# A change to a kernel

A Trainium2 kernel in raw Bass. Each change is traced through the code before it is run; then its result is given, and at the end why.

## The inputs

From the reference program:

~~~python
D_MODEL = 1024
BATCH = 1
SEQ = 512
DEPTH = 2
DEC_BATCH = 1
DEC_SEQ = 64
PAST_LEN = 1024
CHUNK = 64
N_MIXERS = 2
N_A = (DEPTH + 1) // 2
N_B = DEPTH // 2
SGU_CHUNK = 128
D_SGU = 2 * D_MODEL
SGU_GROUP_DIM = 128
SGU_GROUPS = D_SGU // SGU_GROUP_DIM
N_HEADS = 16
Q_LORA = 384
KV_LORA = 256
NOPE_DIM = 64
ROPE_DIM = 32
V_DIM = 64
QK_DIM = NOPE_DIM + ROPE_DIM
ATTN_SCALE = 1.0 / math.sqrt(QK_DIM)
ROPE_BASE = 10000.0
Q_BLOCK = 128
D_FF = 4 * D_MODEL
EPS = 1e-6
NEG_INF = -1e30
kernel_name = 'streaming_sgu_mla_hybrid_step'
_drawn_inputs = setup_inputs
def setup_inputs(seed: int = 0) -> dict:
    key = jax.random.key(seed)
    ks = jax.random.split(key, 24)
    def nrm(k, shape, scale):
        return jax.random.normal(k, shape, jnp.float32) * scale
    def gain(k, shape):
        return 1.0 + 0.1 * jax.random.normal(k, shape, jnp.float32)
    return {
        'x_prompt': nrm(ks[0], (BATCH, SEQ, D_MODEL), 1.0),
        'x_sample': nrm(ks[1], (DEC_BATCH, DEC_SEQ, D_MODEL), 1.0),
        'cache_kv_latent': nrm(ks[2], (N_B, DEC_BATCH, PAST_LEN, KV_LORA), 1.0),
        'cache_k_rope': nrm(ks[3], (N_B, DEC_BATCH, PAST_LEN, ROPE_DIM), 1.0),
        'mix_norm_g': gain(ks[4], (DEPTH, D_MODEL)),
        'mlp_norm_g': gain(ks[5], (DEPTH, D_MODEL)),
        'sgu_w_in': nrm(ks[6], (N_A, D_MODEL, 2 * D_SGU), D_MODEL ** -0.5),
        'sgu_norm_g': gain(ks[7], (N_A, D_SGU)),
        'sgu_w_s': nrm(ks[8], (N_A, SGU_GROUPS, SGU_CHUNK, SGU_CHUNK), 0.5 * SGU_CHUNK ** -0.5),
        'sgu_b_s': gain(ks[9], (N_A, SGU_GROUPS, SGU_CHUNK)),
        'sgu_w_out': nrm(ks[10], (N_A, D_SGU, D_MODEL), D_SGU ** -0.5),
        'mla_w_in': nrm(ks[11], (N_B, D_MODEL, Q_LORA + KV_LORA + ROPE_DIM), D_MODEL ** -0.5),
        'mla_q_norm_g': gain(ks[12], (N_B, Q_LORA)),
        'mla_kv_norm_g': gain(ks[13], (N_B, KV_LORA)),
        'mla_w_uq': nrm(ks[14], (N_B, Q_LORA, N_HEADS * QK_DIM), Q_LORA ** -0.5),
        'mla_w_ukv': nrm(ks[15], (N_B, KV_LORA, N_HEADS * (NOPE_DIM + V_DIM)), KV_LORA ** -0.5),
        'mla_q_nope_g': gain(ks[16], (N_B, NOPE_DIM)),
        'mla_q_rope_g': gain(ks[17], (N_B, ROPE_DIM)),
        'mla_k_nope_g': gain(ks[18], (N_B, NOPE_DIM)),
        'mla_k_rope_g': gain(ks[19], (N_B, ROPE_DIM)),
        'mla_w_o': nrm(ks[20], (N_B, N_HEADS * V_DIM, D_MODEL), (N_HEADS * V_DIM) ** -0.5),
        'mlp_w_up': nrm(ks[21], (DEPTH, D_MODEL, D_FF), D_MODEL ** -0.5),
        'mlp_w_down': nrm(ks[22], (DEPTH, D_FF, D_MODEL), D_FF ** -0.5),
    }
def setup_inputs(seed=0):
    import zlib
    import numpy as np
    out = dict(_drawn_inputs(seed))
    spreads = {}
    factors = {'cache_k_rope': 3.539,
     'mla_q_norm_g': 8.0,
     'mla_q_nope_g': 8.0,
     'mla_q_rope_g': 8.0,
     'mla_k_nope_g': 8.0}
    for name, (base, spread) in spreads.items():
        noise = np.random.default_rng([zlib.crc32(name.encode()), seed]).standard_normal(out[name].shape)
        drawn = base * np.exp(spread * noise) if base else spread * noise
        out[name] = jnp.asarray(drawn.astype(out[name].dtype))
    for name, factor in factors.items():
        out[name] = (out[name] * factor).astype(out[name].dtype)
    return out
~~~

## The kernel

This version passes the check below. Parts that the changes do not touch are left out, as marked.

~~~python
from contextlib import ExitStack
import numpy as np
import concourse.bass as bass
from concourse import mybir
F32 = mybir.dt.float32
F32R = mybir.dt.float32r
ALU = mybir.AluOpType
ACT = mybir.ActivationFunctionType
AX_X = mybir.AxisListType.X
P = 128
D = 1024
KD = D // P
SEQ, DEC, PAST = 512, 64, 1024
T = SEQ + DEC
TH = T // 2
NT = 5
ROWS = [P] * 4 + [DEC]
CHUNK = 64
DS = 2 * D
GROUPS = DS // P
DFF = 4 * D
HEADS, NOPE, ROPE, VD = 16, 64, 32, 64
# ... lines 23 to 32 left out
UNIT = 1024
SLOTS = 4
SCRATCH = 26112
U_V = 0
U_SGU = 16
U_MLP0 = 48
# ... lines 39 to 43 left out
ORDER8 = (0, 4, 1, 5, 2, 6, 3, 7)
PAIRS = 4
NPAIRS = 2 * PAIRS
A11, S1, S2, A12, S4, A22, S3 = range(7)
FACTORS = 7
B11, B21, B22, T1, T2, T3, T4 = range(7)
HIDDEN = {A12: 0, S1: 1, A22: 2, A11: 3, S4: 4, S3: 5, S2: 6}
OPERAND = {A11: B11, A12: B21, S4: B22, A22: T4, S1: T1, S2: T2, S3: T3}
ON_POOL, ON_DVE = (A11, A12, S4, A22, S3), (S1, S2)
# ... lines 53 to 68 left out
    before = n - 1 if n else NPAIRS - 1
# ... lines 70 to 74 left out
    return made_count(n, f, ON_POOL if f in ON_POOL else ON_DVE)
# ... lines 76 to 86 left out
    COPIES += [(_n, 2), (_n, 3)] + ([(_n + 1, 1)] if _n + 1 < PAIRS else [])
Q_COPY = len(COPIES)
def read_count(what, n):
# ... lines 90 to 95 stand in the diff
B_SGU, B_O = 0, 16
D_IN = U_MLP0
D_GRP, D_O = D_IN + 8, D_IN + 24
L_IN = U_MLP0
# ... lines 100 to 116 left out
SCORE_BANKS, PIECE_BANK, PROMPT_OUT, SAMPLE_OUT = (0, 1, 7), 2, 5, 6
# ... lines 118 to 169 left out
    at, used, plan = 0, {}, {}
# ... lines 171 to 179 left out
def build_trunk(nc, xt, gains, stream, ws, bs, sgu_gcol, sgu_grow, cache_ct, cache_krt, lat_g, q_nope_g,
                q_rope_g, k_nope_g, rope_cs, mask_rows, out_x, out_kv, out_kr, out_v):
    with ExitStack() as ctx:
        sem_of = lambda name: ctx.enter_context(nc.semaphore(name))
# ... lines 184 to 190 left out
        def place(name, shape, dt, at):
            return nc.alloc_sbuf_tensor_at(name, shape, dt, offset=at)
# ... lines 193 to 201 left out
        hid_hi = place("hid_hi", [P, KD, T], F32R, b_at)
        hid_lo = place("hid_lo", [P, KD, T], F32R, b_at + 4 * KD * T)
# ... lines 204 to 208 left out
        v_at = region(4 * NT * DS)
        raw = new("raw", [P, SLOTS, UNIT])
        w_hi = new("w_hi", [P, SLOTS, UNIT], F32R)
        w_lo_at = region(4 * SLOTS * UNIT)
        w_lo = place("w_lo", [P, SLOTS, UNIT], F32R, w_lo_at)
# ... lines 214 to 229 left out
        b_bc = place("b_bc", [P, 8, P], F32, s_at + 4096)
# ... lines 231 to 237 left out
        r_at = region(SCRATCH)
        bump = [r_at]
        def scratch(name, shape, dt=F32):
# ... lines 241 to 243 left out
            return place(name, shape, dt, at)
        rms_bc = scratch("rms_bc", [P, T])
        sq_sum = scratch("sq_sum", [P, T])
        act_t = scratch("act_t", [P, 2, T])
        u_buf = place("u_buf", [P, 4, TH], F32, bump[0] - 8 * T)
        x_hi_sums = place("x_hi_sums", [P, 3, PAIRS, TH], F32R, bump[0])
        assert bump[0] + 12 * PAIRS * TH <= r_at + SCRATCH
        mixed = scratch("mixed", [P, T])
# ... lines 252 to 257 stand in the diff
        rope_b = scratch("rope_b", [P, NT, HG, ROPE])
        k_sq = scratch("k_sq", [P, 2, HG * NOPE])
        q_sq = scratch("q_sq", [P, 2, HG * QK])
        k_norm = scratch("k_norm", [P, 3, HG, NOPE])
        bump[0] = r_at
        probs = scratch("probs", [P, DEEP, SEQ])
        probs_s = scratch("probs_s", [P, 2, SKEYS])
        turned = scratch("turned", [P, DEEP, SEQ])
# ... lines 266 to 268 left out
        sgu_g = new("sgu_g", [P, GROUPS])
# ... lines 270 to 279 left out
        rms_v = new("rms_v", [P, NT])
# ... lines 281 to 294 left out
        ps = ctx.enter_context(nc.psum_tensor("ps", [P, 8, 512], F32))
# ... lines 296 to 298 left out
        half_loaded = sem_of("half_loaded")
        cache_loaded = sem_of("cache_loaded")
        rows_loaded = sem_of("rows_loaded")
        stored = sem_of("stored")
        raw_loaded = [sem_of(f"raw_loaded{i}") for i in range(SLOTS)]
        split_hi = sem_of("split_hi")
        split_lo = sem_of("split_lo")
        half_raw = sem_of("half_raw")
        first_half = sem_of("first_half")
        unit_done = sem_of("unit_done")
# ... lines 309 to 317 left out
        xg_set = sem_of("xg_set")
        xt_set = sem_of("xt_set")
        x_cast = sem_of("x_cast")
# ... lines 321 to 326 stand in the diff
        ident_zero = sem_of("ident_zero")
        ident_set = sem_of("ident_set")
        tile_read = sem_of("tile_read")
# ... lines 330 to 350 left out
        v_out_set = sem_of("v_out_set")
        vn_ready = sem_of("vn_ready")
        u_set = sem_of("u_set")
        mix_done = sem_of("mix_done")
        mix_read = sem_of("mix_read")
        y_set = sem_of("y_set")
        hid_sq = sem_of("hid_sq")
        hid_hi_set = sem_of("hid_hi_set")
        hid_ready = sem_of("hid_ready")
# ... lines 360 to 408 left out
        ds = bass.ds
# ... lines 410 to 416 left out
        def halves(a):
            return a.rearrange("p (n c) -> p n c", n=2)
        def tile_psum(slot):
            b = TILE_BANKS[slot]
            return ps[:, b:b + 2, 0:TH]
        def cols(t):
# ... lines 423 to 429 left out
        def block_of(w, b):
            return w[:, b // 2, (b % 2) * 512:(b % 2) * 512 + 512]
        def factor(n, f):
            top, low = 2 * n % SLOTS, 2 * n % SLOTS + 1
            return {A11: raw[:, top, 0:512], A12: raw[:, top, 512:UNIT], A22: raw[:, low, 512:UNIT],
                    S1: ps[:, S1_BANK, :], S2: ps[:, S2_BANK, :], S3: raw[:, low, 0:512],
# ... lines 436 to 441 stand in the diff
            lo = x_lo_last[:, 0, op - 4, :] if k == PAIRS - 1 else x_lo_sums[:, k, op - 4, :]
            return x_hi_sums[:, op - 4, k, :], lo
        def x_low_sums(k):
            return x_lo_last[:, 0] if k == PAIRS - 1 else x_lo_sums[:, k]
        def low_wait(eng, mlp, q, n, f):
            if f in ON_POOL:
                eng.wait_ge(w_low_set, q * Q_LOW + (mlp * 4 * Q_LOW + low_count(n, f)))
            else:
                eng.wait_ge(low_set, q * Q_DVE_LOW + (mlp * 4 * Q_DVE_LOW + low_count(n, f)))
        def loads_of(unit):
            return unit // SLOTS * 16 + 16
# ... lines 453 to 475 left out
        def out_part(n):
            bank = ps[:, PROMPT_OUT, :]
# ... lines 478 to 503 left out
        def _(sp):
# ... lines 505 to 509 left out
            for u in range(1, SLOTS):
                sp.dma_start(raw[:, u, :], stream[u]).then_inc(raw_loaded[u], 16)
                load_x(2 * u)
                load_x(2 * u + 1)
            def plain(first, end, lows):
                for unit in range(first, end):
                    sp.wait_ge(split_lo, unit - first + lows + 1)
                    sp.dma_start(raw[:, unit % SLOTS, :], stream[unit]).then_inc(raw_loaded[unit % SLOTS], 16)
            def pairs(mlp, q, unit0, last):
                for n in range(NPAIRS - 2 if last else NPAIRS):
# ... lines 520 to 526 stand in the diff
            sp.wait_ge(lat_ready, 3 * NT)
            sp.wait_ge(krr_step, 9)
            sp.dma_start(out_kv[0:SEQ, :].rearrange("(t p) c -> p t c", p=P),
                         lat[:, 0:4, QL:QL + KL]).then_inc(stored, 16)
            sp.dma_start(out_kv[SEQ:T, :], lat[0:DEC, 4, QL:QL + KL]).then_inc(stored, 16)
            sp.dma_start(out_kr[0:SEQ, :].rearrange("(t p) c -> p t c", p=P),
                         krr[:, 0:4, NOPE:QK]).then_inc(stored, 16)
            sp.dma_start(out_kr[SEQ:T, :], krr[0:DEC, 4, NOPE:QK]).then_inc(stored, 16)
# ... lines 535 to 538 left out
        def _(pool):
            loads, units = pool.alloc_register("loads"), pool.alloc_register("units")
# ... lines 541 to 551 left out
            def split(u, n, i, first=False, done_shift=0, high_shift=0):
                if not first:
                    pool.reg_mov(loads, i * 16 + 16)
                    pool.reg_mov(units, n + (done_shift - SLOTS + 1))
                    pool.wait_ge(ident_zero, 1)
                    pool.wait_ge(unit_done, units)
                pool.wait_ge(raw_loaded[u], 16 if first else loads)
                nc.gpsimd.tensor_scalar(w_hi[:, u, :], raw[:, u, :], 1.0, 0.0, ALU.mult, ALU.add).then_inc(split_hi, 1)
                pool.wait_ge(split_hi, n + (high_shift + 1))
                nc.gpsimd.tensor_tensor(w_lo[:, u, :], raw[:, u, :], w_hi[:, u, :].bitcast(F32),
                                        ALU.subtract).then_inc(split_lo, 1)
            left, right = slice(0, UNIT // 2), slice(UNIT // 2, UNIT)
            pool.wait_ge(half_raw, 16)
            nc.gpsimd.tensor_scalar(w_hi[:, 0, left], raw[:, 0, left], 1.0, 0.0, ALU.mult, ALU.add).then_inc(first_half, 1)
            pool.wait_ge(first_half, 1)
            nc.gpsimd.tensor_tensor(w_lo[:, 0, left], raw[:, 0, left], w_hi[:, 0, left].bitcast(F32),
                                    ALU.subtract).then_inc(first_half, 1)
            pool.wait_ge(raw_loaded[0], 16)
            nc.gpsimd.tensor_scalar(w_hi[:, 0, right], raw[:, 0, right], 1.0, 0.0, ALU.mult, ALU.add).then_inc(split_hi, 1)
            pool.wait_ge(split_hi, 1)
            nc.gpsimd.tensor_tensor(w_lo[:, 0, right], raw[:, 0, right], w_hi[:, 0, right].bitcast(F32),
                                    ALU.subtract).then_inc(split_lo, 1)
# ... lines 574 to 580 stand in the diff
                u = j % SLOTS
                pool.wait_ge(unit_cast, j + 1)
                nc.gpsimd.tensor_tensor(w_lo[:, u, :], raw[:, u, :], w_hi[:, u, :].bitcast(F32),
                                        ALU.subtract).then_inc(split_lo, 1)
            def add_square(i, s):
                pool.wait_ge(x_sq, 2 * i + (8 * s - 7))
                pool.wait_ge(sq_added, i + (9 * s - 7))
                nc.gpsimd.tensor_tensor(sq_sum[:], sq_sum[:], act_t[:, 0, :], ALU.add).then_inc(sq_added, 1)
# ... lines 589 to 689 left out
        def _(pe):
# ... lines 691 to 695 left out
            def feature_tile(u, f, n, operand, ready, count, middle=None):
                pe.wait_ge(split_lo, n + 1)
                pe.wait_ge(tile_read, f + 1)
                pe.wait_ge(ready, count - 1)
                o_hi, o_lo = operand
                for k in range(KD):
                    if k == KD - 1:
                        pe.wait_ge(ready, count)
                    if k == KD // 2 and middle:
                        middle()
                    for n2 in range(2):
                        tok = slice(n2 * TH, n2 * TH + TH)
                        last = three(tile_psum(u % 2)[:, n2, :], w_hi[:, u, k * P:(k + 1) * P],
                                     w_lo[:, u, k * P:(k + 1) * P], o_hi[:, k, tok], o_lo[:, k, tok],
                                     k == 0, k == KD - 1)
                last.then_inc(unit_done, 1)
# ... lines 712 to 772 left out
            for j in range(2):
# ... lines 774 to 787 left out
                last.then_inc(unit_done, 1)
# ... lines 789 to 792 left out
            def spread_first():
                pe.wait_ge(tok_read, 10 + 15)
                norm_spread(0)
# ... lines 796 to 814 stand in the diff
                            out = ps[:, b, t * P:(t + 1) * P] if t < 4 else ps[:, b + 1, 0:DEC]
                            last = nc.tensor.matmul(out, vn[0:r, u % 2, t, :],
# ... lines 817 to 826 stand in the diff
            def product(n, f, ks=range(PAIRS), before_last=None):
                up = n < PAIRS
                op, bank = (OPERAND if up else HIDDEN)[f], pair_banks(n)[BANK[up][f]]
                for k in ks:
                    if k == PAIRS - 1 and before_last:
                        before_last()
                    w = slice((f % 2) * 512 + k * P, (f % 2) * 512 + k * P + P)
                    out, first, last = ps[:, bank, 0:TH], f in OPENS[up] and k == 0, k == PAIRS - 1
                    l_hi, l_lo = w_hi[:, f // 2, w], w_lo[:, f // 2, w]
                    r_hi, r_lo = x_operand(op, k) if up else (op_hi[:, op, k, :], op_lo[:, op, k, :])
                    nc.tensor.matmul(out, l_hi, r_hi, start=first, stop=False, skip_group_check=True)
                    nc.tensor.matmul(out, l_hi, r_lo, start=False, stop=False, skip_group_check=True)
                    done = nc.tensor.matmul(out, l_lo, r_hi, start=False, stop=last, skip_group_check=True)
# ... lines 840 to 1179 left out
            def o_parts(ks, last=False):
                for k in ks:
                    for n2 in range(2):
                        tok = slice(n2 * TH, n2 * TH + TH)
                        done = three(tile_psum(0)[:, n2, :], w_hi[:, 0, k * P:(k + 1) * P], w_lo[:, 0, k * P:(k + 1) * P],
# ... lines 1185 to 1200 left out
        def _(dve):
# ... lines 1202 to 1215 left out
            def low_part(m, s, nth=None):
                nth = m if nth is None else nth
                dve.wait_ge(h_hi_set, nth + (4 * s + 1))
                xm, hm, lm = x[:, ds(m, 1), :], h_hi[:, ds(m, 1), :], h_lo[:, ds(m, 1), :]
# ... lines 1220 to 1222 left out
            def add_square(m, slot, s, nth=None):
# ... lines 1224 to 1226 left out
                nc.vector.tensor_tensor(sq_sum[:], sq_sum[:], act_t[:, slot, :], ALU.add).then_inc(sq_added, 1)
            def add_last_squares(s):
                dve.wait_ge(x_sq, 8 * s)
                dve.wait_ge(sq_added, 9 * s - 7 + PAIRS - 1)
                nc.vector.tensor_tensor(sq_sum[:], sq_sum[:], act_t[:, 0, :], ALU.add).then_inc(sq_added, 1)
# ... lines 1232 to 1242 stand in the diff
            for k in range(KD):
                low_part(k, 0)
            for n in range(2 * KD):
                half = sq_sum[:, n % 2 * TH:n % 2 * TH + TH]
# ... lines 1247 to 1261 left out
            nc.vector.tensor_scalar(ss_v1[:], ss_v1[:], 1.0 / DS, EPS, ALU.mult, ALU.add).then_inc(rms_v_step, 1)
# ... lines 1263 to 1266 left out
            def norm_v(g, slot):
                for tiles, r in ((slice(0, 4), P), (slice(4, 5), DEC)):
                    n = tiles.stop - tiles.start
# ... lines 1270 to 1275 stand in the diff
                    for u in range(4):
                        slot = u % 2
                        m = i * 4 + u
                        g = i * 4 + (half * 8 + u)
                        f = i * 4 + (half * 16 + u)
                        if u == 0:
                            norm_v(g, slot)
                        dve.wait_ge(unit_done, f + (U_SGU + 1))
                        nc.vector.tensor_tensor(halves(act_t[:, slot, :]), tile_psum(slot), halves(rms_bc[:]),
                                                ALU.mult).then_inc(tile_read, 1)
                        if u < 3:
                            norm_v(g + 1, 1 - slot)
                        dve.wait_ge(mix_done, g + 1)
                        if u:
                            dve.wait_ge(hid_ready, g)
                        b = 4 + 2 * slot
                        bias = b_bc[:, ds(m, 1), :]
                        nc.vector.scalar_tensor_tensor(
                            out=mixed[:, 0:SEQ].rearrange("p (c i) -> p c i", c=4),
                            in0=ps[:, b, :].rearrange("p (c i) -> p c i", c=4), scalar=sgu_g[:, ds(g, 1)],
                            in1=bias.broadcast_to([P, 4, P]), op0=ALU.mult, op1=ALU.add).then_inc(mix_read, 1)
                        nc.vector.scalar_tensor_tensor(
                            out=mixed[:, SEQ:T].unsqueeze(1), in0=ps[:, b + 1:b + 2, 0:DEC],
                            scalar=sgu_g[:, ds(g, 1)], in1=bias[:, :, 0:DEC], op0=ALU.mult,
                            op1=ALU.add).then_inc(mix_read, 1)
                        dve.wait_ge(u_set, g + 1)
                        dve.wait_ge(mix_read, g * 2 + 6)
                        nc.vector.tensor_tensor(mixed[:], mixed[:], act_t[:, slot, :], ALU.mult).then_inc(y_set, 1)
                        dve.wait_ge(hid_hi_set, g + 1)
# ... lines 1305 to 1315 stand in the diff
                low_wait_cast(mlp, q, n, f)
                nc.vector.tensor_tensor(block_of(w_lo, f), factor(n, f) if src is None else src,
                                        block_of(w_hi, f).bitcast(F32), ALU.subtract).then_inc(low_set, 1)
            def sum_count(mlp, q, n, which):
                return q * Q_SUM + (mlp * 4 * Q_SUM + 4 * n + which + 1)
            def first_sums(mlp, q, n, unit0, part, s2=None):
                top, low = 2 * n % SLOTS, 2 * n % SLOTS + 1
                s1, s2 = ps[:, S1_BANK, :], factor(n, S2) if s2 is None else s2
# ... lines 1324 to 1332 left out
            def last_sums(mlp, q, n, part, s2=None):
                top, low = 2 * n % SLOTS, 2 * n % SLOTS + 1
                s2 = factor(n, S2) if s2 is None else s2
# ... lines 1336 to 1342 left out
            def project_to_mlp(mlp, f0, n0, s, unit0):
                r, own_s2 = mlp, ps[:, FIRST_S2_BANK, :]
                clear_sums()
                for j in range(KD):
                    k, second = j // 2, j % 2
# ... lines 1348 to 1350 left out
                    xm = x[:, m, :].rearrange("p (n c) -> p n c", n=2)
# ... lines 1352 to 1360 left out
                    else:
# ... lines 1362 to 1372 left out
                        nc.vector.tensor_tensor(x_low_sums(k), hb[:, 5:8, :],
                                                x_hi_sums[:, :, k, :].bitcast(F32), ALU.subtract).then_inc(x_low_set, 1)
# ... lines 1375 to 1378 left out
                            last_sums(mlp, 0, 0, part, own_s2)
                    elif j == 5:
                        low_sum(mlp, 0, 0, S1)
# ... lines 1382 to 1391 stand in the diff
                def done(q, n, f):
                    dve.wait_ge(prod_done, q * Q_PROD + (mlp * 4 * Q_PROD + prod_count(n, f)))
                def clipped(dst, src, tokens):
                    return nc.vector.scalar_tensor_tensor(out=dst, in0=src, scalar=0.0, in1=rms_bc[:, tokens],
                                                          op0=ALU.max, op1=ALU.mult)
                FIRST, SECOND = slice(0, TH), slice(TH, T)
# ... lines 1398 to 1488 left out
                    def add(f, m, cols, bank):
                        done(q, n, f)
                        dve.wait_ge(bank_read, q * Q_READ + (mlp * 4 * Q_READ + read_count(f, n) - 1))
                        nc.vector.tensor_tensor(x[:, m, cols], ps[:, bank, 0:TH], x[:, m, cols],
                                                ALU.add).then_inc(bank_read, 1)
# ... lines 1494 to 1765 left out
        def _(act):
# ... lines 1767 to 1844 left out
            def gate(half):
                with act.Fori(0, 2, 1) as i:
                    for u in range(4):
                        m = i * 4 + u
                        g = i * 4 + (half * 8 + u)
                        act.wait_ge(tile_read, i * 4 + (half * 16 + u + 3))
                        nc.scalar.activation(act_t[:, u % 2, :], act_t[:, u % 2, :], ACT.Gelu).then_inc(u_set, 1)
                        act.wait_ge(y_set, g + 1)
                        nc.scalar.copy(hid_hi[:, ds(m, 1), :], mixed[:].unsqueeze(1)).then_inc(hid_hi_set, 1)
# ... lines 1854 to 1863 left out
            def operands_to_mlp(mlp, s, f0, d0, unit0):
                act.wait_ge(stored, 16)
                for j in range(KD):
                    k, second = j // 2, j % 2
# ... lines 1868 to 1876 left out
                    else:
# ... lines 1878 to 1884 left out
                        nc.scalar.copy(x_hi_sums[:, :, k, :], hb[:, 5:8, :]).then_inc(x_cast, 1)
                    if j == 5:
                        act.wait_ge(unit_done, d0 + 6)
                        for f in (A11, A12, S1, S2):
                            cast_block(mlp, 0, 0, f, unit0, ps[:, FIRST_S2_BANK, :] if f == S2 else None)
                        nc.scalar.activation(rms_tok[:, 0:1], rms_tok[:, 0:1], ACT.Sqrt)
                    elif j == 6:
# ... lines 1892 to 1902 stand in the diff
                def done(q, n, f):
                    act.wait_ge(prod_done, q * Q_PROD + (mlp * 4 * Q_PROD + prod_count(n, f)))
                def read(q, what, n):
                    act.wait_ge(bank_read, q * Q_READ + (mlp * 4 * Q_READ + read_count(what, n)))
                def cast_next(q, n, f):
                    done(q, n, f)
# ... lines 1909 to 2152 left out
            act.wait_ge(stored, 16 * (5 + KD))
def _units(*blocks):
    out = []
    for w, k_tiles, pitch in blocks:
        u = np.zeros((P, UNIT), np.float32)
        for k in range(k_tiles):
            u[:, k * pitch:k * pitch + w.shape[1]] = w[k * P:(k + 1) * P]
        out.append(u)
# ... lines 2161 to 2166 stand in the diff
    for c in range(4):
# ... lines 2168 to 2174 stand in the diff
            out += _feature_major(up[layer][:, q * D:(q + 1) * D], 0, ORDER8)
            out += _feature_major(down[layer], q * D, ORDER8)
        return out
    units += mlp(0)
    for lo, hi in ((0, QL), (QL, QL + KL + ROPE)):
        units += _units(*[(np.concatenate([mla_in[k * P:(k + 1) * P, lo:hi] for k in (j, j + 4)]), 2, 512)
# ... lines 2181 to 2186 left out
        both = np.concatenate([kv[:, heads, :NOPE].reshape(KL, -1), kv[:, heads, NOPE:].reshape(KL, -1)], 1)
# ... lines 2188 to 2192 left out
def _rope_tables():
    half = ROPE // 2
# ... lines 2195 to 2201 left out
        at = slice(t * P, t * P + r)
# ... lines 2203 to 2249 left out
~~~

## The check

Each version is built for the chip and then run in the instruction-level simulator with its race detector on. The run must end, and the outputs must be finite and agree with the reference within bounds. A version can fail by a data race, a semaphore race, a deadlock, NaN or inf, wrong values, a read of memory that it has not written, or a refusal by the build. The simulator fills memory that was never written with NaN and refuses most reads of bytes that still belong to an earlier tile. The race detector takes semaphore waits and drains, with what follows from them, as order. Queue order serves between TensorE's matmuls and transposes, except in the row-tile case below; on another engine it does not order a compute instruction's write after an earlier compute instruction's read, whatever the distance. It also counts as data races, when nothing orders them, two engines on one PSUM bank and 32-partition quadrant, reads included; two matmuls from different row tiles of one tiling mode into one bank and quadrant; and two Pool instructions in which different Q7 cores both read or both write the same 16 partitions, the cores being counted from each operand's start partition. A wait on an engine's compute instruction covers its earlier compute instructions. Most reads of SBUF or PSUM bytes last written under another tensor's name are refused, padding included.

## Change 1, to the kernel above

~~~diff
--- before.py
+++ after.py
@@ -90,6 +90,17 @@
     return READS.index((what, n)) + 1
 def copy_count(n, which):
     return COPIES.index((n, which)) + 1
+BACK_FIRST, BACK_LATER = (A11, S1, A12, S2, A22, S4, S3), (A11, A12, S1, S2, A22, S4, S3)
+def back_order(p):
+    return BACK_LATER if p else BACK_FIRST
+def back_count(p, f):
+    return 7 * p + back_order(p).index(f) + 1
+def back_cast_count(p, f):
+    return 7 * p + back_order(max(p - 1, 0)).index(f) + 1
+def back_low_count(p, f):
+    return 5 * p + (A11, A12, A22, S4, S3).index(f) + 1 if f in ON_POOL else 2 * p + (S1, S2).index(f) + 1
+def back_sum_count(p, f):
+    return 4 * p + (S1, S2, S4, S3).index(f) + 1
 Q_SUM, Q_LIFT = 4 * NPAIRS, NPAIRS
 Q_SQ, Q_T, Q_OPC, Q_OPL_POOL, Q_OPL = 2 * PAIRS, 4 * PAIRS, 3 * PAIRS + 2, 2 * PAIRS, PAIRS + 3
 F_SGU, F_O = 0, 32
@@ -252,6 +263,15 @@
         v_out = scratch("v_out", [DEC, DS])
         junk = scratch("junk", [P, 512])
         late_sq = place("late_sq", [P, 3, T], F32, bump[0] - 4 * 512 - 4 * DS)
+        back_raw = place("back_raw", [P, 4, TH], F32, bump[0] - 4 * 512)
+        assert bump[0] - 4 * 512 + 16 * TH <= r_at + SCRATCH
+        back_out = place("back_out", [P, 2, 3, TH], F32R, bump[0] - 4 * 512 - 4 * DS)
+        back_act = place("back_act", [P, 3, TH], F32R, r_at + 8 * T)
+        v_spent = place("v_spent", [P, NT, DS], F32R, v_at)
+        back_hi = (back_out[:, 0], v_spent[:, 0:3, 0:TH], v_spent[:, 0:3, 2 * TH:3 * TH],
+                   v_spent[:, 4, 0:3 * TH].rearrange("p (t c) -> p t c", t=3))
+        back_lo = (back_out[:, 1], v_spent[:, 0:3, TH:2 * TH],
+                   v_spent[:, 3, 0:3 * TH].rearrange("p (t c) -> p t c", t=3), back_act[:])
         bump[0] = r_at
         q_tok = scratch("q_tok", [P, NT, HG, QK])
         rope_a = scratch("rope_a", [P, NT, HG, ROPE])
@@ -321,6 +341,16 @@
         x_low_set = sem_of("x_low_set")
         low_set = sem_of("low_set")
         w_sum_set = sem_of("w_sum_set")
+        back_t = sem_of("back_t")
+        back_t_cast = sem_of("back_t_cast")
+        back_t1_low = sem_of("back_t1_low")
+        back_t_low = sem_of("back_t_low")
+        back_sum = sem_of("back_sum")
+        back_cast = sem_of("back_cast")
+        back_w_low = sem_of("back_w_low")
+        back_low = sem_of("back_low")
+        back_done = sem_of("back_done")
+        back_read = sem_of("back_read")
         t_set = sem_of("t_set")
         ones_set = sem_of("ones_set")
         set_up = sem_of("set_up")
@@ -436,6 +466,24 @@
                     S4: w_sum[n % 2][:]}[f]
         def pair_banks(n):
             return (4, 5, 6) if n % 2 == 0 else (0, 1, 2)
+        def back_banks(p):
+            return (4, 5, 6) if p % 2 else (2, 1, 0)
+        def back_factor(p, f):
+            top, low = 2 * p % SLOTS, 2 * p % SLOTS + 1
+            if p == 0 and f in (S1, S2, S4):
+                return {S1: raw[:, low, 0:512], S2: raw[:, top, 0:512], S4: raw[:, top, 512:UNIT]}[f]
+            return factor(p, f)
+        def back_low_wait(eng, p, f):
+            eng.wait_ge(back_w_low if f in ON_POOL else back_low, back_low_count(p, f))
+        def back_operand(f, k):
+            if f in (A11, S1):
+                at = slice(0, TH) if f == A11 else slice(TH, T)
+                return hid_hi[:, 2 * k, at], hid_lo[:, 2 * k, at]
+            if f in (A12, S4):
+                at = slice(0, TH) if f == A12 else slice(TH, T)
+                return hid_hi[:, 2 * k + 1, at], hid_lo[:, 2 * k + 1, at]
+            n = (S2, S3, A22).index(f)
+            return back_hi[k][:, n], back_lo[k][:, n]
         def x_operand(op, k):
             if op < 4:
                 return x_hi_four[:, op, k, :], x_lo_four[:, op, k, :]
@@ -520,7 +568,14 @@
                     sp.wait_ge(w_low_set, q * Q_LOW + (mlp * 4 * Q_LOW + lows_of(n)))
                     for j in (2 * n + 4, 2 * n + 5):
                         sp.dma_start(raw[:, j % SLOTS, :], stream[q * 16 + (unit0 + j)]).then_inc(raw_loaded[j % SLOTS], 16)
-            plain(SLOTS, U_MLP0 + SLOTS, 0)
+            plain(SLOTS, U_SGU + 12, 0)
+            for p in range(4):
+                if p == 0:
+                    sp.wait_ge(back_low, back_low_count(p, S2))
+                sp.wait_ge(back_w_low, back_low_count(p, S3))
+                for unit in (U_SGU + 12 + 2 * p, U_SGU + 13 + 2 * p):
+                    sp.dma_start(raw[:, unit % SLOTS, :], stream[unit]).then_inc(raw_loaded[unit % SLOTS], 16)
+            plain(U_SGU + 20, U_MLP0 + SLOTS, U_SGU + 16)
             for q in range(4):
                 pairs(0, q, U_MLP0, False)
             plain(U_IN + SLOTS, U_GRP + 2 * SLOTS, L_IN)
@@ -574,7 +629,45 @@
             for u in range(1, SLOTS):
                 split(u, u, 0, first=True)
             LATER = dict(done_shift=D_IN - U_IN, high_shift=-(U_IN + SLOTS - U_MLP0))
-            with pool.Fori(1, U_MLP0 // SLOTS, 1) as i:
+            with pool.Fori(1, U_SGU // SLOTS + 1, 1) as i:
+                for u in range(SLOTS):
+                    split(u, i * SLOTS + u, i)
+            def split_unit(unit, free, count):
+                u = unit % SLOTS
+                pool.wait_ge(free, count)
+                pool.wait_ge(raw_loaded[u], loads_of(unit))
+                nc.gpsimd.tensor_scalar(w_hi[:, u, :], raw[:, u, :], 1.0, 0.0, ALU.mult, ALU.add).then_inc(split_hi, 1)
+                pool.wait_ge(split_hi, unit + 1)
+                nc.gpsimd.tensor_tensor(w_lo[:, u, :], raw[:, u, :], w_hi[:, u, :].bitcast(F32),
+                                        ALU.subtract).then_inc(split_lo, 1)
+            def back_operands_low(k):
+                pool.wait_ge(back_t_cast, 2 * k + 2)
+                nc.gpsimd.tensor_tensor(back_lo[k], back_raw[:, 1:4, :], back_hi[k].bitcast(F32),
+                                        ALU.subtract).then_inc(back_t_low, 1)
+            def back_weight_low(p, f):
+                pool.wait_ge(back_cast, back_cast_count(p, f))
+                nc.gpsimd.tensor_tensor(block_of(w_lo, f), back_factor(p, f), block_of(w_hi, f).bitcast(F32),
+                                        ALU.subtract).then_inc(back_w_low, 1)
+            for u in range(3):
+                split_unit(U_SGU + 4 + u, unit_done, U_SGU + u + 1)
+            back_operands_low(0)
+            split_unit(U_SGU + 7, unit_done, U_SGU + 4)
+            back_operands_low(1)
+            back_weight_low(0, A11)
+            back_weight_low(0, A12)
+            back_operands_low(2)
+            back_weight_low(0, A22)
+            back_weight_low(0, S4)
+            back_operands_low(3)
+            back_weight_low(0, S3)
+            for p in range(1, PAIRS):
+                for f in (A11, A12, A22, S4, S3):
+                    back_weight_low(p, f)
+            pool.sem_inc(split_hi, 8)
+            pool.sem_inc(split_lo, 8)
+            for u, f in enumerate((S1, S2, S4, S3)):
+                split_unit(U_SGU + 16 + u, back_done, back_count(PAIRS - 1, f))
+            with pool.Fori(U_SGU // SLOTS + 5, U_MLP0 // SLOTS, 1) as i:
                 for u in range(SLOTS):
                     split(u, i * SLOTS + u, i)
             def low_unit(j):
@@ -796,19 +889,22 @@
             for c in range(1, 4):
                 token_chunk(c, c % 2, 4 * c, 512, pack=True, between={2: spread_first} if c == 3 else None)
             pe.wait_ge(rms_bc_set, 2)
-            with pe.Fori(0, 2, 1) as half:
-                pe.reg_mov(filled, half * 48 + 48)
+            def gating(half):
                 pe.wait_ge(set_up, SETUPS)
-                pe.wait_ge(half_loaded, filled)
+                pe.wait_ge(half_loaded, half * 48 + 48)
+                if half:
+                    pe.wait_ge(back_read, back_count(PAIRS - 2, S3))
                 with pe.Fori(0, 2, 1) as i:
                     for u in range(4):
-                        f = half * 16 + i * 4 + u
-                        g = half * 8 + i * 4 + u
+                        f = i * 4 + (half * 16 + u)
+                        g = i * 4 + (half * 8 + u)
                         m = i * 4 + u
                         feature_tile(u, f, f + U_SGU, H, h_ready, KD)
                         pe.wait_ge(tok_read, 10 + 20)
                         pe.wait_ge(vn_ready, g * 2 + 2)
                         pe.wait_ge(mix_read, g * 2 + 2)
+                        if half:
+                            pe.wait_ge(back_read, back_count(PAIRS - 1, S3))
                         b = 4 + 2 * (u % 2)
                         for t in range(NT):
                             r = ROWS[t]
@@ -817,10 +913,63 @@
                                                     ws_sb[0:r, ds(m, 1), 0:r].rearrange("p o i -> p (o i)"),
                                                     start=True, stop=True)
                         last.then_inc(mix_done, 1)
-                with pe.Fori(0, 2, 1) as i:
-                    for u in range(4):
-                        f = half * 16 + i * 4 + (8 + u)
-                        feature_tile(u, f, f + U_SGU, HID, hid_ready, half * 8 + (B_SGU + 8))
+            def back_product(p, f, ks=range(PAIRS)):
+                x_bank, y_bank, z_bank = back_banks(p)
+                bank = {A11: x_bank, S2: x_bank, S3: x_bank, A12: y_bank, A22: y_bank, S1: z_bank, S4: z_bank}[f]
+                for k in ks:
+                    w = slice((f % 2) * 512 + k * P, (f % 2) * 512 + k * P + P)
+                    out, first, last = ps[:, bank, 0:TH], f in (A11, A12, S1, A22) and k == 0, k == PAIRS - 1
+                    l_hi, l_lo = w_hi[:, f // 2, w], w_lo[:, f // 2, w]
+                    r_hi, r_lo = back_operand(f, k)
+                    nc.tensor.matmul(out, l_hi, r_hi, start=first, stop=False, skip_group_check=True)
+                    nc.tensor.matmul(out, l_hi, r_lo, start=False, stop=False, skip_group_check=True)
+                    done = nc.tensor.matmul(out, l_lo, r_hi, start=False, stop=last, skip_group_check=True)
+                if PAIRS - 1 in ks:
+                    done.then_inc(back_done, 1)
+            def back_first():
+                most, last = range(PAIRS - 1), (PAIRS - 1,)
+                back_low_wait(pe, 0, A11)
+                pe.wait_ge(tile_read, 2 + 7)
+                pe.wait_ge(hid_ready, 7)
+                back_product(0, A11)
+                back_low_wait(pe, 0, S1)
+                pe.wait_ge(tile_read, 2 + 8)
+                pe.wait_ge(back_t1_low, PAIRS)
+                back_product(0, S1)
+                back_low_wait(pe, 0, A12)
+                back_product(0, A12, most)
+                back_low_wait(pe, 0, S2)
+                pe.wait_ge(back_t_low, PAIRS - 1)
+                pe.wait_ge(back_read, back_count(0, A11))
+                back_product(0, S2, most)
+                pe.wait_ge(hid_ready, 8)
+                back_product(0, A12, last)
+                pe.wait_ge(back_t_low, PAIRS)
+                back_product(0, S2, last)
+                for f, free in ((A22, A12), (S4, S1), (S3, S2)):
+                    back_low_wait(pe, 0, f)
+                    pe.wait_ge(back_read, back_count(0, free))
+                    back_product(0, f)
+            def back_later(p):
+                for f, free in ((A11, None), (A12, None), (S1, None), (S2, A11), (A22, A12), (S4, S1), (S3, S2)):
+                    back_low_wait(pe, p, f)
+                    if free is not None:
+                        pe.wait_ge(back_read, back_count(p, free))
+                    elif p > 1:
+                        pe.wait_ge(back_read, back_count(p - 2, S3))
+                    else:
+                        pe.wait_ge(mix_read, 4 + 16)
+                    back_product(p, f)
+            gating(0)
+            back_first()
+            for p in range(1, PAIRS):
+                back_later(p)
+            pe.sem_inc(unit_done, 8)
+            gating(1)
+            with pe.Fori(0, 2, 1) as i:
+                for u in range(4):
+                    f = i * 4 + (24 + u)
+                    feature_tile(u, f, f + U_SGU, HID, hid_ready, B_SGU + 16)
             OPENS = {True: (A11, S1), False: (A11, A12, S1, A22)}
             BANK = {True: {S2: 0, S3: 0, A22: 0, A11: 1, A12: 1, S4: 1, S1: 2},
                     False: {A11: 0, S2: 0, S3: 0, A12: 1, A22: 1, S1: 2, S4: 2}}
@@ -1232,11 +1381,6 @@
                 for n, sq in enumerate((late_sq[:, 0, :], late_sq[:, 1, :], late_sq[:, 2, :], act_t[:, 1, :])):
                     dve.wait_ge(sq_added, 9 * s - 7 + PAIRS + n)
                     nc.vector.tensor_tensor(sq_sum[:], sq_sum[:], sq, ALU.add).then_inc(sq_added, 1)
-            def add_to_x(u, m, f, n):
-                dve.wait_ge(unit_done, n + 1)
-                dve.wait_ge(tile_read, f + 2)
-                xm = x[:, ds(m, 1), :].rearrange("p o (n c) -> p (o n) c", n=2)
-                nc.vector.tensor_tensor(xm, tile_psum(u % 2), xm, ALU.add).then_inc(tile_read, 1)
             nc.vector.memset(ws_sb[CHUNK:P, :, 0:CHUNK], 0.0).then_inc(set_up, 1)
             clear_sums()
             dve.wait_ge(gains_loaded, 16)
@@ -1270,6 +1414,151 @@
                     nc.vector.tensor_tensor(vn[0:r, slot, tiles, :], v[0:r, tiles, ds(g * P, P)],
                                             rms_v[0:r, tiles].unsqueeze(2).broadcast_to([r, n, P]),
                                             ALU.mult).then_inc(vn_ready, 1)
+            def back_gate():
+                first, second = slice(0, TH), slice(TH, T)
+                dve.wait_ge(half_loaded, 48)
+                norm_v(0, 0)
+                for m in range(8):
+                    slot, k = m % 2, m // 2
+                    y = mixed if slot else sq_sum
+                    dve.wait_ge(unit_done, U_SGU + 1 + m)
+                    nc.vector.tensor_tensor(halves(act_t[:, slot, :]), tile_psum(slot), halves(rms_bc[:]),
+                                            ALU.mult).then_inc(tile_read, 1)
+                    if m < 7:
+                        norm_v(m + 1, 1 - slot)
+                    dve.wait_ge(mix_done, m + 1)
+                    if m:
+                        dve.wait_ge(hid_ready, m)
+                    b = 4 + 2 * slot
+                    bias = b_bc[:, m:m + 1, :]
+                    nc.vector.scalar_tensor_tensor(
+                        out=y[:, 0:SEQ].rearrange("p (c i) -> p c i", c=4),
+                        in0=ps[:, b, :].rearrange("p (c i) -> p c i", c=4), scalar=sgu_g[:, m:m + 1],
+                        in1=bias.broadcast_to([P, 4, P]), op0=ALU.mult, op1=ALU.add).then_inc(mix_read, 1)
+                    nc.vector.scalar_tensor_tensor(
+                        out=y[:, SEQ:T].unsqueeze(1), in0=ps[:, b + 1:b + 2, 0:DEC],
+                        scalar=sgu_g[:, m:m + 1], in1=bias[:, :, 0:DEC], op0=ALU.mult,
+                        op1=ALU.add).then_inc(mix_read, 1)
+                    dve.wait_ge(u_set, m + 1)
+                    dve.wait_ge(mix_read, 2 * m + 6)
+                    nc.vector.tensor_tensor(y[:], y[:], act_t[:, slot, :], ALU.mult).then_inc(y_set, 1)
+                    dve.wait_ge(y_set, m + 1)
+                    if slot == 0:
+                        nc.vector.tensor_tensor(back_raw[:, 0, :], y[:, second], y[:, first],
+                                                ALU.subtract).then_inc(back_t, 1)
+                        dve.wait_ge(hid_hi_set, m + 1)
+                        nc.vector.tensor_tensor(hid_lo[:, m, first], y[:, first], hid_hi[:, m, first].bitcast(F32),
+                                                ALU.subtract).then_inc(hid_ready, 1)
+                    else:
+                        if k:
+                            dve.wait_ge(back_t_low, k)
+                        nc.vector.tensor_tensor(back_raw[:, 2, :], y[:, second], sq_sum[:, second],
+                                                ALU.subtract).then_inc(back_t, 1)
+                        dve.wait_ge(back_t, 4 * k + 1)
+                        nc.vector.tensor_tensor(back_raw[:, 1, :], y[:, second], back_raw[:, 0, :],
+                                                ALU.subtract).then_inc(back_t, 1)
+                        dve.wait_ge(back_t, 4 * k + 3)
+                        nc.vector.tensor_tensor(back_raw[:, 3, :], y[:, first], back_raw[:, 1, :],
+                                                ALU.subtract).then_inc(back_t, 1)
+                        dve.wait_ge(hid_hi_set, m + 1)
+                        nc.vector.tensor_tensor(hid_lo[:, m, :], y[:], hid_hi[:, m, :].bitcast(F32),
+                                                ALU.subtract).then_inc(hid_ready, 1)
+                        dve.wait_ge(back_t_cast, 2 * k + 1)
+                        nc.vector.tensor_tensor(hid_lo[:, m - 1, second], back_raw[:, 0, :],
+                                                hid_hi[:, m - 1, second].bitcast(F32),
+                                                ALU.subtract).then_inc(back_t1_low, 1)
+                    if m == 0:
+                        nc.vector.scalar_tensor_tensor(out=v_out[:], in0=v[0:DEC, 4, :], scalar=rms_v[0:DEC, 4:5],
+                                                       in1=v_out[:], op0=ALU.mult, op1=ALU.mult).then_inc(v_out_set, 1)
+                    elif m == 3:
+                        back_weight_sum(0, S1)
+                    elif m == 5:
+                        back_weight_low(0, S1)
+                        back_weight_sum(0, S2)
+                    elif m == 6:
+                        back_weight_low(0, S2)
+                        back_weight_sum(0, S4)
+                back_weight_sum(0, S3)
+            def back_weight_low(p, f):
+                dve.wait_ge(back_cast, back_cast_count(p, f))
+                nc.vector.tensor_tensor(block_of(w_lo, f), back_factor(p, f), block_of(w_hi, f).bitcast(F32),
+                                        ALU.subtract).then_inc(back_low, 1)
+            def back_weight_sum(p, f):
+                unit = U_SGU + 8 + 2 * p
+                top, low = 2 * p % SLOTS, 2 * p % SLOTS + 1
+                s1, s2 = back_factor(p, S1), back_factor(p, S2)
+                if f == S1:
+                    dve.wait_ge(raw_loaded[low], loads_of(unit))
+                    if p > 1:
+                        dve.wait_ge(back_low, back_low_count(p - 1, S1))
+                    nc.vector.tensor_tensor(s1, raw[:, low, 0:512], raw[:, low, 512:UNIT], ALU.add).then_inc(back_sum, 1)
+                    return
+                dve.wait_ge(back_sum, back_sum_count(p, S1 if f == S2 else S2))
+                if f == S2:
+                    dve.wait_ge(raw_loaded[top], loads_of(unit))
+                    if p == 0:
+                        dve.wait_ge(back_w_low, back_low_count(p, A11))
+                    elif p > 1:
+                        dve.wait_ge(back_low, back_low_count(p - 1, S2))
+                    nc.vector.tensor_tensor(s2, s1, raw[:, top, 0:512], ALU.subtract).then_inc(back_sum, 1)
+                elif f == S4:
+                    if p == 0:
+                        dve.wait_ge(back_w_low, back_low_count(p, A12))
+                    elif p > 2:
+                        dve.wait_ge(back_w_low, back_low_count(p - 2, S4))
+                    nc.vector.tensor_tensor(back_factor(p, S4), raw[:, top, 512:UNIT], s2,
+                                            ALU.subtract).then_inc(back_sum, 1)
+                else:
+                    if p == 0:
+                        dve.wait_ge(back_low, back_low_count(p, S1))
+                    nc.vector.tensor_tensor(raw[:, low, 0:512], raw[:, low, 512:UNIT], s2,
+                                            ALU.subtract).then_inc(back_sum, 1)
+            def back_to_x(p):
+                x_bank, y_bank, z_bank = back_banks(p)
+                first, second = slice(0, TH), slice(TH, T)
+                def add(f):
+                    m, cols, bank = {A11: (p, first, x_bank), A12: (p, first, y_bank), S1: (p + 4, second, z_bank),
+                                     S2: (p, second, x_bank), A22: (p + 4, first, y_bank),
+                                     S4: (p, second, z_bank)}[f]
+                    dve.wait_ge(back_done, back_count(p, f))
+                    dve.wait_ge(back_read, back_count(p, f) - 1)
+                    nc.vector.tensor_tensor(x[:, m, cols], ps[:, bank, 0:TH], x[:, m, cols],
+                                            ALU.add).then_inc(back_read, 1)
+                def add_last():
+                    dve.wait_ge(back_done, back_count(p, S3))
+                    dve.wait_ge(back_read, back_count(p, S3) - 1)
+                    nc.vector.tensor_tensor(halves(x[:, p + 4, :]),
+                                            ps[:, x_bank, 0:TH].unsqueeze(1).broadcast_to([P, 2, TH]),
+                                            halves(x[:, p + 4, :]), ALU.add).then_inc(back_read, 1)
+                add(A11)
+                if p == 0:
+                    back_weight_sum(1, S1)
+                    add(S1)
+                    dve.sem_inc(tile_read, 8)
+                    back_weight_sum(1, S2)
+                    add(A12)
+                    back_weight_sum(1, S4)
+                else:
+                    if p < 3:
+                        back_weight_sum(p + 1, S4)
+                    add(A12)
+                    if p < 3:
+                        back_weight_sum(p + 1, S3)
+                    add(S1)
+                if p < 3:
+                    back_weight_low(p + 1, S1)
+                add(S2)
+                if p == 0:
+                    back_weight_sum(1, S3)
+                if p < 3:
+                    back_weight_low(p + 1, S2)
+                add(A22)
+                if p < 2:
+                    back_weight_sum(p + 2, S1)
+                add(S4)
+                if p < 2:
+                    back_weight_sum(p + 2, S2)
+                add_last()
             def gate(half):
                 dve.wait_ge(half_loaded, half * 48 + 48)
                 with dve.Fori(0, 2, 1) as i:
@@ -1305,11 +1594,6 @@
                         nc.vector.tensor_tensor(hid_lo[:, ds(m, 1), :], mixed[:].unsqueeze(1),
                                                 hid_hi[:, ds(m, 1), :].bitcast(F32),
                                                 ALU.subtract).then_inc(hid_ready, 1)
-            def project_back(f0, n0):
-                with dve.Fori(0, 2, 1) as i:
-                    for u in range(4):
-                        m = i * 4 + u
-                        add_to_x(u, m, m + f0, m + n0)
             def low_wait_cast(mlp, q, n, f):
                 dve.wait_ge(w_cast, q * Q_PROD + (mlp * 4 * Q_PROD + cast_count(n, f)))
             def low_sum(mlp, q, n, f, src=None):
@@ -1382,10 +1666,9 @@
                         low_sum(mlp, 0, 0, S2, own_s2)
                 for part in range(2):
                     first_sums(mlp, 0, 1, unit0, part)
-            gate(0)
-            nc.vector.scalar_tensor_tensor(out=v_out[:], in0=v[0:DEC, 4, :], scalar=rms_v[0:DEC, 4:5],
-                                           in1=v_out[:], op0=ALU.mult, op1=ALU.mult).then_inc(v_out_set, 1)
-            project_back(8, U_SGU + 8)
+            back_gate()
+            for p in range(PAIRS):
+                back_to_x(p)
             gate(1)
             project_to_mlp(0, 24, U_SGU + 24, 1, U_MLP0)
             def mlp_sums(mlp, unit0, spread_n, last_s):
@@ -1892,11 +2175,42 @@
                         act.wait_ge(unit_done, d0 + 7)
                         for f in (A22, S4):
                             cast_block(mlp, 0, 0, f, unit0)
-            gate(0)
+            def back_weight_cast(p, f):
+                if f in (A11, A12, A22):
+                    u = 2 * p % SLOTS + (f == A22)
+                    act.wait_ge(raw_loaded[u], loads_of(U_SGU + 8 + 2 * p))
+                else:
+                    read_last = {S1: S2, S2: S3}.get(f, f) if p else f
+                    act.wait_ge(back_sum, back_sum_count(p, read_last))
+                nc.scalar.copy(block_of(w_hi, f), back_factor(p, f)).then_inc(back_cast, 1)
+            def back_gate():
+                for m in range(8):
+                    slot, k = m % 2, m // 2
+                    act.wait_ge(tile_read, m + 3)
+                    nc.scalar.activation(act_t[:, slot, :], act_t[:, slot, :], ACT.Gelu).then_inc(u_set, 1)
+                    act.wait_ge(y_set, m + 1)
+                    if slot == 0:
+                        nc.scalar.copy(hid_hi[:, m, 0:TH], sq_sum[:, 0:TH]).then_inc(hid_hi_set, 1)
+                        act.wait_ge(back_t, 4 * k + 1)
+                        nc.scalar.copy(hid_hi[:, m, TH:T], back_raw[:, 0, :]).then_inc(back_t_cast, 1)
+                    else:
+                        nc.scalar.copy(hid_hi[:, m, :], mixed[:]).then_inc(hid_hi_set, 1)
+                        act.wait_ge(back_t, 4 * k + 4)
+                        if k == 0:
+                            act.wait_ge(stored, 16)
+                        nc.scalar.copy(back_hi[k], back_raw[:, 1:4, :]).then_inc(back_t_cast, 1)
+                    if m == 0:
+                        act.wait_ge(v_out_set, 1)
+                        act.dma_start(out_v, v_out[:]).then_inc(stored, 16)
+                    for f in ((), (), (), (), (A11, S1), (A12, S2), (A22, S4), (S3,))[m]:
+                        back_weight_cast(0, f)
+            back_gate()
             act.wait_ge(mix_read, 4 + 16)
             load_half(1)
-            act.wait_ge(v_out_set, 1)
-            act.dma_start(out_v, v_out[:]).then_inc(stored, 16)
+            for p in range(PAIRS - 1):
+                for f in back_order(p):
+                    act.wait_ge(back_done, back_count(p, f))
+                    back_weight_cast(p + 1, f)
             gate(1)
             operands_to_mlp(0, 1, 24, U_SGU + 24, U_MLP0)
             def mlp_casts(mlp, unit0, s, spread_n, last_s):
@@ -2161,6 +2475,8 @@
     return out
 def _feature_major(w, rows, tiles):
     return _units(*[(w[rows:rows + 8 * P, m * P:(m + 1) * P], 8, P) for m in tiles])
+def _even_first(w):
+    return np.concatenate([w[k * P:(k + 1) * P] for k in (0, 2, 4, 6, 1, 3, 5, 7)])
 def _weight_stream(sgu_in, sgu_out, up, down, mla_in, uq, ukv, wo):
     units = []
     v_part = sgu_in[:, DS:]
@@ -2168,7 +2484,7 @@
         units += _units(*[(v_part[2 * j * P:2 * (j + 1) * P, c * 512:(c + 1) * 512], 2, 512) for j in range(4)])
     for half in range(2):
         units += _feature_major(sgu_in[:, half * D:(half + 1) * D], 0, range(8))
-        units += _feature_major(sgu_out, half * D, range(8) if half == 0 else ORDER8)
+        units += _feature_major(sgu_out if half else _even_first(sgu_out[0:D]), half * D, ORDER8)
     def mlp(layer):
         out = []
         for q in range(4):
~~~

### Trace

1. Hunks in order.
- Counting helpers `back_order`, `back_count` and relatives.
- Overlays `back_raw`, `back_out`, `back_act`, `v_spent`, giving `back_hi`/`back_lo`.
- Ten semaphores.
- `back_banks`, `back_factor`, `back_operand`.
- SP: `plain` cut at units 28 and 36, four pair loads between.
- Pool: splits to unit 23, operand and weight lows, `sem_inc` by 8, splits 32 to 35.
- PE: gating in Python halves, seven-product back projection, `unit_done` plus 8.
- DVE: `back_gate`, `back_weight_sum`, `back_to_x`, `tile_read` plus 8; `project_back` removed.
- ACT: `back_gate`, weight casts; the `v_out` store moves to m=0.
- Host: `_even_first` and `ORDER8` for half 0.

2. Is the algebra right? The weight sums are S1=A21+A22, S2=S1-A11, S4=A12-S2 and S3=A22-S2=A11-A21. `back_raw` rows hold T1=B12-B11, T2=B22-T1, T3=B22-B12 and B21-T2. Bank x collects A11, then S2, then S3. Added to x:
- (p, first): P1+P2.
- (p, second): P1+P6 plus P5+P3.
- (p+4): P1+P6+P7 on both halves, plus the A22 product on first and P5 on second.

These are the four Winograd outputs, the last operand's sign being already turned. `_even_first` puts even input tiles in columns 0:512. `ORDER8` puts output tile p in the top unit and p+4 in the low unit. `back_operand` maps S2,S3,A22 to rows 1,2,3 of `back_raw`. This agrees.

3. Accumulation flags: A11, A12, S1 and A22 start with k=0. S2/S3 continue bank x and S4 continues z. A22 restarts y after `back_read` of A12. One open group per bank, so by the Trainium skill's PSUM page no other group's bits are cleared. Each continuing product waits for the DVE read of the partial sum.

4. Scratch bytes. `act_t` is at 4608..9216, `mixed` to 11520, `v_out` to 19712, `junk` to 21760. `back_raw` takes 19712..24320, under 26112. `back_out` takes 11520..18432, inside `v_out`. `back_act` takes 4608..8064, inside `act_t`. Growth fits.

5. Can `back_out` overwrite `v_out` during its store? ACT issues the DMA at m=0 and does `wait_ge(stored, 16)` before the k=0 cast at m=1. Pool's low needs `back_t_cast` 2, so it is later. Closed.

6. Does `v_spent` destroy live `v`? k=1 at m=3 writes columns 0:576 of tiles 0..2, groups 0..4. `norm_v(4)` is earlier on DVE than `back_t` 8. k=2 at m=5 reaches column 864, group 6, and `norm_v(6)` is earlier. k=3 uses tile 4. The `v_out` product reads all of tile 4 only at m=0. Gate(1) needs columns from 1024. All safe.

7. `back_act` lies over `act_t`. Pool writes it after `back_t_cast` 8, hence after the m=7 gate multiply. DVE rewrites `act_t` in gate(1) after `back_done` 28. Safe.

8. `back_raw` reuse. Row 0 at m=2 was read by the T1 low at m=1; `wait_ge(y_set, 3)` names a later DVE instruction and covers it. Rows 1..3 wait `back_t_low` k. `sq_sum` as y at m=2 waits `hid_ready` 2, after its last DVE read, and ACT's read was covered by `hid_hi_set`. The chain `back_t` 4k+1, +3, +4 matches issue order.

9. Weight buffers. Casts of block 0,1 occur at ACT m=4,5 into slots 0,1; `tile_read` 7,8 means tiles 4,5 are finished. Slots 2,3 follow at m=6,7. p=0 S2 overwrites A11 in `raw` after `back_w_low` 1; S4 overwrites A12 after 2; S3 overwrites S1 after `back_low` 1. For p>0 the cast of S1 waits the S2 sum, and the cast of S2 waits the S3 sum. DVE and ACT therefore do not share those PSUM banks at once.

10. Deadlock trial. DVE m=5 waits `back_cast` 2; ACT gives it at m=4 from `back_sum` 1 at m=3. It then waits `back_w_low` 1; Pool needs `unit_done` 20 and `back_t_cast` 4, both earlier. At m=6 DVE needs `back_cast` 4 and `back_w_low` 2; ACT m=5 supplies the casts. In `back_to_x(0)`, low(1,S2) needs `back_cast` 11, which needs `back_sum` 8, issued just before. Then sum(2,S1) needs unit 28/29 loads, free at `back_low` 2 and `back_w_low` 5. p=1 low(2,S2) needs `back_cast` 18 and `back_sum` 12, given before `add(S1)`. p=2 sum(3,S4) needs `back_w_low` 9. No cycle appears.

11. Stream counts. Unit 27 waits `split_lo` 24. Pair loads put 28..35 in slots 0..3. Unit 36 waits 33; Pool has 24+8, then unit 32 gives 33. Splits 32..35 wait `back_done` 24,25,27,28, the last users of their slots. The final Fori begins at i=9, unit 36, `unit_done` 33.

12. Could the `sem_inc` calls satisfy a wait early? Before the PE increment, `tile_read` 10 proves `unit_done` 24 landed. DVE's `tile_read` increment follows `add(S1)`, so PE has passed its wait for 10. Pool's follow casts that depend on PE work after tile 7. Gate(1) then finds 18 for f=16, 17, and f=18 waits 19, given by tile 16's read. Ordered.

13. Banks. p=0 uses 2,1,0. A11 in bank 2 waits only `tile_read` 9, tile 6; bank 0 waits 10, tile 7. Does tile 7 occupy bank 2? `TILE_BANKS` is left out. The two waits fit slot 0 on banks 2,3 and slot 1 on 0,1, and nothing printed contradicts that. p=1 banks 4,5,6 wait `mix_read` 20. p=2 waits `back_read` 7. Gate(1) tiles wait 21, and mixes wait 28. The place of `w_sum` is also left out; p=0 does not use it.

14. Visibility to PE. A11 waits `hid_ready` 7; S1 waits `back_t1_low` 4, later than `hid_ready` 8; S2 k=3 waits `back_t_low` 4. Pool operands are all SBUF; S1 and S2, which sit in PSUM from p=1, are handled by DVE and ACT. `x` additions wait `back_read` count-1.

15. Forecast: no printed line yields a fault. The riskiest access is A11 at p=0 into bank 2, closed by `pe.wait_ge(tile_read, 2 + 7)` if slot 0 holds banks 2,3; the unseen `TILE_BANKS` and `w_sum` placement are the remaining risk. A pass is expected.

Verdict before the run: it passes the check (chance of passing: 77 in 100).

### Result

The version passed the check.

## Why change 1 passed

A near version failed with a data race:

~~~text
PsumBankConflict: PSUM bank conflict (core 0): DVE READ(ps) and the earlier Activation READ(ps) both use PSUM bank 7, partitions 0-31, and nothing orders them: the earlier instruction is Activation instruction #123 and engine DVE is only synchronized with Activation instructions through #116.
Prior Instruction I-13523 : ACT TensorCopy wait:S[back_sum]>=5 out=[dt.float32r@w_hi_61_set+512:[[4096, 128], [1, 512]]] in=[dt.float32@ps_set+3584:[[4096, 128], [1, 512]]]  update:S[back_cast]++1
[cut]
~~~

From that version to this one:

~~~diff
--- before.py
+++ after.py
@@ -2181,5 +2181,6 @@
                     act.wait_ge(raw_loaded[u], loads_of(U_SGU + 8 + 2 * p))
                 else:
-                    act.wait_ge(back_sum, back_sum_count(p, f))
+                    read_last = {S1: S2, S2: S3}.get(f, f) if p else f
+                    act.wait_ge(back_sum, back_sum_count(p, read_last))
                 nc.scalar.copy(block_of(w_hi, f), back_factor(p, f)).then_inc(back_cast, 1)
             def back_gate():
~~~

The weak spot is p=1 onward, where `back_factor(p, S1)` falls through to `ps[:, S1_BANK, :]`. The failing cast writes `w_hi` at +512, block 1 (S1), and reads `ps` at 3584 = 7 × 512, so bank 7.

In the near version that cast waited `back_sum_count(1, S1)` = 5. The increment to 5 says that the sum is written. It does not say that DVE has finished reading it. DVE's next access to bank 7 is the S2 sum, whose input is `s1`; the message does not name the DVE instruction, but this is likely the read that met the cast. Two engines' reads of one bank and quadrant, when nothing orders them, count as a conflict by the checker's rule. The Trainium skill's PSUM page also lists ScalarE-read with VectorE-read as a collision.

The passing version waits `read_last = {S1: S2, S2: S3}.get(f, f) if p else f`. The S1 cast now needs `back_sum` 6, after the S2 sum has read `s1`. The S2 cast of p=1 needs 8, after the S4 and S3 sums have read `s2`. DVE's next read, `back_weight_low`, waits for `back_cast`, so it comes after the cast. At p=0 both sums lie in `raw`, which is SBUF, so the earlier wait suffices there.

The trace in hindsight. The forecast was right. Step 9 decided it: it names both later waits and concludes that DVE and ACT do not share those banks at once. The near version's message confirms that this was the live risk.

Step 9 has one false phrase, "Casts of block 0,1 occur at ACT m=4,5 into slots 0,1": blocks 0 and 1 (A11, S1) are both cast at m=4 into slot 0, and blocks 3 and 2 at m=5 into slot 1. Its finding stands.

Step 13 rested on the left-out `TILE_BANKS` and the left-out place of `w_sum`. The pass settles both doubts for the simulator; a chip run is not run.

To carry over. When a sum kept in PSUM is read by two engines, make each engine's read wait for the other's reads of that bank and quadrant that are to come before it; a wait for the write alone leaves read against read open.
